# A change to a kernel

A Trainium2 kernel in Tile for eight cores. Each change is traced through the code before it is run; then its result is given, and at the end why.

## The inputs

From the reference program:

~~~python
D_MODEL = 1024
BATCH = 1
SEQ = 1024
DEPTH = 1
DEC_BATCH = 1
DEC_SEQ = 1024
PAST_LEN = 128
D_MIX = D_MODEL
MLA_HEADS = 4
NOPE_DIM = 128
ROPE_DIM = 64
V_DIM = 128
QK_DIM = NOPE_DIM + ROPE_DIM
Q_LORA = 256
KV_LORA = 128
ROPE_THETA = 10000.0
Q_BLOCK = 128
MLA_WIDTH = MLA_HEADS * V_DIM
FOURIER_WIDTH = D_MIX - MLA_WIDTH
F_GROUPS = 8
F_GROUP_DIM = FOURIER_WIDTH // F_GROUPS
D_IN = Q_LORA + KV_LORA + ROPE_DIM + FOURIER_WIDTH
D_FF = int(math.ceil(8 * D_MODEL / 3 / 256) * 256)
N_MOD = 6
EPS = 1e-6
kernel_name = "hybrid_mla_fnet_adaln_encoder"
_drawn_inputs = setup_float32
def setup_float32(seed: int = 0) -> dict:
    key = jax.random.key(0)
    ks = jax.random.split(key, 24)
    f32 = jnp.float32
    def nrm(k, shape, fan_in, mult=1.0):
        return jax.random.normal(k, shape, f32) * (mult * fan_in ** -0.5)
    def gain(k, shape):
        return 1.0 + 0.05 * jax.random.normal(k, shape, f32)
    return {
        "x_prompt": jax.random.normal(ks[0], (BATCH, SEQ, D_MODEL), f32),
        "x_sample": jax.random.normal(ks[1], (DEC_BATCH, DEC_SEQ, D_MODEL), f32),
        "c_prompt": jax.random.normal(ks[2], (BATCH, D_MODEL), f32),
        "c_sample": jax.random.normal(ks[3], (DEC_BATCH, D_MODEL), f32),
        "w_ada": nrm(ks[4], (DEPTH, D_MODEL, N_MOD * D_MODEL), D_MODEL, 0.5),
        "b_ada": 0.02 * jax.random.normal(ks[5], (DEPTH, N_MOD * D_MODEL), f32),
        "g_mix": gain(ks[6], (DEPTH, D_MODEL)),
        "w_in": nrm(ks[7], (DEPTH, D_MODEL, D_IN), D_MODEL),
        "g_q_lat": gain(ks[8], (DEPTH, Q_LORA)),
        "w_uq": nrm(ks[9], (DEPTH, Q_LORA, MLA_HEADS * QK_DIM), Q_LORA),
        "g_kv_lat": gain(ks[10], (DEPTH, KV_LORA)),
        "w_ukv": nrm(ks[11], (DEPTH, KV_LORA, MLA_HEADS * (NOPE_DIM + V_DIM)), KV_LORA),
        "w_four": nrm(ks[12], (DEPTH, F_GROUPS, F_GROUP_DIM, F_GROUP_DIM), F_GROUP_DIM),
        "w_out": nrm(ks[13], (DEPTH, D_MIX, D_MODEL), D_MIX),
        "g_ffn": gain(ks[14], (DEPTH, D_MODEL)),
        "w_gate": nrm(ks[15], (DEPTH, D_MODEL, D_FF), D_MODEL),
        "w_up": nrm(ks[16], (DEPTH, D_MODEL, D_FF), D_MODEL),
        "w_down": nrm(ks[17], (DEPTH, D_FF, D_MODEL), D_FF),
        "g_final": gain(ks[18], (D_MODEL,)),
    }
def setup_float32(seed=0):
    import zlib
    import numpy as np
    out = dict(_drawn_inputs(seed))
    spreads = {}
    factors = {'b_ada': 2.799,
     'g_mix': 6.41,
     'g_q_lat': 8.0,
     'w_uq': 3.144,
     'g_kv_lat': 8.0,
     'g_ffn': 3.898}
    for name, (base, spread) in spreads.items():
        noise = np.random.default_rng([zlib.crc32(name.encode()), seed]).standard_normal(out[name].shape)
        drawn = base * np.exp(spread * noise) if base else spread * noise
        out[name] = __import__('jax').numpy.asarray(drawn.astype(out[name].dtype))
    for name, factor in factors.items():
        out[name] = (out[name] * factor).astype(out[name].dtype)
    return out
def setup_inputs():
    return {k: jnp.asarray(v).astype(jnp.bfloat16) for k, v in setup_float32(0).items()}
~~~

## The kernel

This version passes the check below. Parts that the changes do not touch are left out, as marked.

~~~python
import math
import ml_dtypes
import numpy as np
import concourse.bass as bass
import concourse.tile as tile
from concourse import mybir
from concourse.libnrt import PhysicalAddress, get_dma_mask_from_physical, logical_to_physical_core_id
BF = mybir.dt.bfloat16
F32 = mybir.dt.float32
H = mybir.dt.float16
I32 = mybir.dt.int32
AF = mybir.ActivationFunctionType
ALU = mybir.AluOpType
AX = mybir.AxisListType
EPS = 1e-6
GROUP = [list(range(8))]
ALL8 = ("core_a", "core_b", "hbm")
NF = 22
SC = 1.0 / math.sqrt(192.0)
ON_ACT = ('C0', 'C3', 'C5', 'C6', 'C7', 'O0', 'O1', 'O2', 'O3', 'O5', 'O6', 'O7', 'ac0', 'ac1', 'cm', 'fc0', 'fc2', 'hh00', 'hh11', 'kc', 'kx1', 'qx1', 'wc0', 'yc1', 'ys0', 'ys1', 'zc0', 'zc1')
def input_shard_spec():
    return {
        "x_prompt": (None, ALL8, None),
        "x_sample": (None, ALL8, None),
        "c_prompt": (None, ALL8),
        "c_sample": (None, ALL8),
        "w_ada": (None, ALL8, None),
        "w_four": (None, ("core_b", "hbm"), None, None),
    }
def _consts():
    bf = ml_dtypes.bfloat16
    n = np.arange(512, dtype=np.float64)
    two_pi = 2 * np.pi / 1024.0
    def cols(step, first, m):
        th = two_pi * np.outer(n, first + step * np.arange(m))
        return np.stack([np.cos(th), np.sin(th)], axis=1).reshape(4, 128, 2 * m).transpose(1, 0, 2)
    tab = np.concatenate([cols(4, 0, 129)[:, 0:2].reshape(128, -1), cols(4, 2, 128)[:, 0:2].reshape(128, -1), cols(2, 1, 256).reshape(128, -1)], axis=1)
    i = np.arange(64)
    ph = 2 * np.pi * np.outer(i, i) / 64.0
    cc = np.zeros((128, 3, 128))
    for g in range(2):
        sl = slice(64 * g, 64 * g + 64)
        cc[sl, 0, sl] = np.cos(ph) / 256.0
        cc[sl, 1, sl] = np.sin(ph) / 256.0
        cc[sl, 2, sl] = -np.sin(ph) / 256.0
    inv = 1.0 / (10000.0 ** (np.arange(0, 64, 2, dtype=np.float64) / 64))
    ang = np.arange(1024, dtype=np.float64)[:, None] * inv[None, :]
    co, si = np.cos(ang), np.sin(ang)
    rk = np.concatenate([co, co, -si, si], axis=1).reshape(8, 128, 128).astype(np.float32)
    rq = np.zeros((8, 128, 2, 128), np.float32)
    cT = np.concatenate([co, co], axis=1).T
    sT = np.concatenate([-si, si], axis=1).T
    for r in range(8):
        for h in range(2):
            rq[r, 64 * h:64 * h + 64, 0] = cT[:, 128 * r:128 * r + 128]
            rq[r, 64 * h:64 * h + 64, 1] = sT[:, 128 * r:128 * r + 128]
    p = np.arange(128)
    return dict(
        same=(p[:, None] % 32 == p[None, :] % 32).astype(np.float32),
        ident=np.concatenate([np.eye(128).astype(bf).view(np.uint16), np.eye(128).astype(np.float16).view(np.uint16)], axis=1).view(np.float16),
        tab=np.ascontiguousarray(tab).astype(np.float16),
        cs=cc.reshape(128, 384).astype(np.float16),
        rkq=np.concatenate([rk, rq.reshape(8, 128, 256)], axis=2).astype(np.float16),
    )
def kernel(tc, ins, outs):
    nc = tc.nc
    K = {k: nc.inline_tensor(v, name="cst_" + k) for k, v in _consts().items()}
    V, A, G, T = nc.vector, nc.scalar, nc.gpsimd, nc.tensor
    KB = 1024
    with tc.sbuf_pool(name="sb", bufs=1) as sb, \
            tc.sbuf_pool(name="wk", bufs=2) as wk, \
            tc.sbuf_pool(name="mm", bufs=1) as mm, \
            tc.tile_pool(name="dr", bufs=1, space=bass.MemoryType.DRAM) as dr, \
            tc.psum_pool(name="psa", bufs=2) as psa, \
            tc.psum_pool(name="psb", bufs=4) as psb:
        def big():
            return psa.tile([128, 1024], F32, name="big", tag="big")
        def small(shape=(128, 512), dt=F32):
            return psb.tile(list(shape), dt, name="small", tag="small")
        size_of = {BF: 2, H: 2, F32: 4}
        cur = [0]
        def at(off, name, shape, dt):
            n = size_of[dt]
            for d in shape[1:]:
                n *= d
            cur[0] = off + (n + 31) // 32 * 32
            return mm.tile(list(shape), dt, name=name, offset=off)
        def nxt(name, shape, dt):
            return at(cur[0], name, shape, dt)
        wada = at(32 * KB, "wada", [128, 6144], BF)
        hT = at(44 * KB, "hT", [128, 8, 2, 128], H)
        win = at(16 * KB, "win", [128, 8, 960], BF)
        stg = nxt("stg", [128, 128], BF)
        w4 = nxt("w4", [128, 128], BF)
        wuq = at(48 * KB, "wuq", [128, 2, 768], BF)
        amat = nxt("amat", [128, 2, 4, 128], H)
        tr = [nxt("tr0", [128, 6, 128], H), nxt("tr1", [128, 6, 128], H)]
        qT = nxt("qT", [128, 2, 2, 128], H)
        qn = nxt("qn", [128, 2, 256], H)
        kvn = nxt("kvn", [128, 2, 2, 128], H)
        kvs = nxt("kvs", [128, 512], H)
        assert cur[0] <= 64 * KB
        tab = at(64 * KB, "tab", [128, 3076], H)
        assert cur[0] <= 73 * KB
        rkq = at(73 * KB, "rkq", [128, 384], H)
        fs = nxt("fs", [128, 8, 128], H)
        fa = nxt("fa", [128, 8, 128], H)
        uv = nxt("uv", [128, 2, 4, 128], H)
        pq = nxt("pq", [128, 2, 514], H)
        ys = nxt("ys", [128, 8, 128], H)
        qr = [nxt("qr0", [128, 4, 128], H), nxt("qr1", [128, 4, 128], H)]
        uu = nxt("uu", [128, 2, 2, 128], H)
        kt1 = nxt("kt1", [128, 2, 64], F32)
        kt2 = nxt("kt2", [128, 2, 64], F32)
        abm = nxt("abm", [128, 3, 128], H)
        cs = nxt("cs", [128, 3, 128], H)
        assert cur[0] <= 92 * KB, cur[0]
        vta = at(92 * KB, "vta", [128, 8, 256], H)
        wukv = at(100 * KB, "wukv", [128, 4, 256], BF)
        qab = nxt("qab", [128, 4, 2, 128], H)
        qpe = nxt("qpe", [128, 2, 2, 128], H)
        ya = nxt("ya", [128, 8, 128], H)
        qsw = nxt("qsw", [128, 2, 2, 128], H)
        assert cur[0] <= 108 * KB, cur[0]
        wout = at(108 * KB, "wout", [128, 8, 1024], BF)
        kva = at(124 * KB, "kva", [128, 8, 512], H)
        xs = at(132 * KB, "xs", [128, 2, 1024], BF)
        cc = cs
        rk, rq = rkq[:, 0:128], rkq[:, 128:384].rearrange("p (a b) -> p a b", a=2)
        PE_, SP_ = mybir.EngineType.PE, mybir.EngineType.SP
        order_cm = tc.manual_schedule(engines={PE_, SP_, mybir.EngineType.DVE, mybir.EngineType.Activation})
        order_cm.__enter__()
        def after(ins, dep):
            tc.add_manual_dep(ins.ins, dep.ins.name, mybir.DependencyInfo(mybir.DependencyClass.Sync, mybir.DependencyReason.DATA), reason="paced load")
            return ins
        pool_last = [None]
        def pool_chain(ins):
            if pool_last[0] is not None:
                tc.add_manual_dep(ins.ins, pool_last[0].ins.name, mybir.DependencyInfo(mybir.DependencyClass.NoSync, mybir.DependencyReason.DATA), reason="pool order")
            pool_last[0] = ins
            return ins
        def marker():
            t = wk.tile([1, 8], F32, name="mark", tag="mark", bufs=8)
            return pool_chain(G.memset(t[:], 0.0))
        def exchange(dst, src, pat, stream):
            with tc.collective(replica_groups=GROUP, shared_outs=[dst], sems=1, stream=stream) as cx:
                inc = cx.remote_dma_broadcast_einops(dst, src, remote_sem=cx.sems[0], **{pat[0]: pat[1]})
                cx.wait_inc(cx.sems[0], inc, acquire=[dst])
            pool_chain(cx.last_trigger)
            return marker()
        epst = sb.tile([128, 4], F32, name="epst")
        for j, n in enumerate((1024.0, 256.0, 128.0)):
            V.memset(epst[:, j:j + 1], n * EPS)
        def rsqrt(ss, n):
            r = wk.tile([128, ss.shape[1]], F32, name="rs", tag=f"rs{ss.shape[1]}", bufs=4)
            j = (1024.0, 256.0, 128.0).index(n)
            A.activation(r[:], ss, AF.Sqrt, bias=epst[:, j:j + 1])
            V.reciprocal(r[:], r[:])
            return r
        def rroot2(ss, n):
            ms = wk.tile([128, 1], F32, name="ms", tag="ms1", bufs=4)
            r = wk.tile([128, 1], F32, name="r", tag="r1", bufs=4)
            add = ss[:, 0:1]
            for j in range(1, ss.shape[1] - 1):
                t = wk.tile([128, 1], F32, name="msp", tag="msp", bufs=4)
                pool_chain(G.tensor_tensor(t[:], add, ss[:, j:j + 1], ALU.add))
                add = t[:]
            pool_chain(G.tensor_scalar(ms[:], ss[:, ss.shape[1] - 1:], add, n * EPS, ALU.add, ALU.add))
            pool_chain(G.tensor_tensor(r[:], ms[:], nhalf[:, 0:1], ALU.pow))
            return r
        def rroot(ss, n, width):
            r = wk.tile([128, width], F32, name="r", tag=f"r{width}", bufs=4)
            ms = wk.tile([128, width], F32, name="ms", tag=f"ms{width}", bufs=4)
            pool_chain(G.tensor_scalar(ms[:], ss, n * EPS, None, ALU.add))
            pool_chain(G.tensor_tensor(r[:], ms[:], nhalf[:, 0:width], ALU.pow))
            return r
        def scaled_copy(n, dst, src, scale):
            if n in ON_ACT:
                A.activation(dst, src, AF.Copy, scale=scale)
            else:
                V.tensor_scalar(dst, src, scale, None, ALU.mult)
        def copy(n, dst, src):
            if n in ON_ACT:
                A.activation(dst, src, AF.Copy)
            else:
                V.tensor_copy(dst, src)
        c2 = sb.tile([128, 2], BF, name="c2")
        nc.scalar.dma_start(c2[:, 0:1], ins["c_prompt"][:].rearrange("o p -> p o"))
        pool_chain(nc.gpsimd.dma_start(c2[:, 1:2], ins["c_sample"][:].rearrange("o p -> p o")))
        warm = sb.tile([1, 8], F32, name="warm")
        V.memset(warm[:], 0.0)
        A.activation(warm[:], warm[:], AF.Tanh)
        ids = sb.tile([128, 256], H, name="ids")
        idb, idt = ids[:, 0:128].bitcast(BF), ids[:, 128:256]
        nhalf = sb.tile([128, 4], F32, name="nhalf")
        V.memset(stg[:], 0.0)
        V.memset(nhalf[:], -0.5)
        V.memset(pq[:, 1, 512:514], 0.0)
        V.memset(w4[:], 0.0)
        for lo in range(0, 2048, 1024):
            nc.sync.dma_start(wada[:, lo:lo + 1024], ins["w_ada"][0][:, lo:lo + 1024])
        nc.sync.dma_start(xs[:, 0, :], ins["x_prompt"][0])
        nc.sync.dma_start(ids[:], K["ident"][:])
        nc.sync.dma_start(xs[:, 1, :], ins["x_sample"][0])
        def load_gains(which, eng):
            for row, nm, nr in which:
                eng.dma_start(stg[row:row + nr, :], ins[nm][0].rearrange("(a b) -> a b", b=128))
        load_gains(((0, "g_mix", 8), (19, "b_ada", 48)), nc.scalar)
        load_gains(((18, "g_kv_lat", 1), (8, "g_ffn", 8), (16, "g_q_lat", 2)), nc.sync)
        pid = G.partition_id()
        pool_chain(nc.gpsimd.dma_start(rkq[:], K["rkq"][bass.ds(pid, 1), :, :].rearrange("o p f -> (o p) f")))
        wsrc = ins["w_in"][0].rearrange("(k p) f -> p k f", p=128)
        def load_win(lo, hi, step):
            return [nc.sync.dma_start(win[:, k:k + step, lo:hi], wsrc[:, k:k + step, lo:hi]) for k in range(0, 8, step)]
        th = sb.tile([128, 2], F32, name="th")
        A.activation(th[:], c2[:], AF.Tanh, scale=0.5)
        scv = sb.tile([128, 2], H, name="scv")
        V.scalar_tensor_tensor(scv[:], th[:], 1.0, c2[:], ALU.add, ALU.mult)
        def matvec_psum(cts):
            p = small((128, 2 * len(cts)))
            for i, ct in enumerate(cts):
                T.matmul(p[:, 2 * i:2 * i + 2], lhsT=wada[:, ct * 128:(ct + 1) * 128], rhs=scv[:], start=True, stop=True)
            return p
        def matvec_copy(p, nm):
            m = sb.tile([128, p.shape[1]], F32, name=nm)
            V.tensor_scalar(m[:], p[:], 0.5, None, ALU.mult)
            return m
        def gather_cols(m):
            allm = sb.tile([128, 8, m.shape[1]], F32, name="all" + m.name)
            trig = exchange(allm[:], m[:], ("repeat", "R p f -> S p R f"), m.name)
            return allm, trig
        def total(allm):
            s = sb.tile([128, allm.shape[2] // 2, 2], F32, name="sum" + allm.name)
            V.tensor_reduce(s[:].rearrange("p a b -> p (a b)"), allm[:].rearrange("p r f -> p f r"), AX.X, ALU.add)
            return s
        def dummy(n):
            p = big()
            for _ in range(n):
                T.matmul(p[:, 0:512], lhsT=idt, rhs=wada[:, 0:512], start=True, stop=True)
        ssx = sb.tile([128, 3], F32, name="ssx")
        rx = []
        def x_scale(s):
            jnk = wk.tile([128, 1024], BF, name="jnk", tag="jnk", bufs=1)
            if s == 0:
                A.activation(jnk[:], xs[:, s, :], AF.Square, accum_out=ssx[:, 0:1])
                rx.append(rroot(ssx[:, 0:1], 1024.0, 1))
            else:
                A.activation(jnk[:, 0:512], xs[:, s, 0:512], AF.Square, accum_out=ssx[:, 1:2])
                jnv = wk.tile([128, 512], BF, name="jnv", tag="jnv", bufs=1)
                V.scalar_tensor_tensor(jnv[:], xs[:, s, 512:1024], 1.0, xs[:, s, 512:1024], ALU.mult, ALU.mult, accum_out=ssx[:, 2:3])
                rx.append(rroot2(ssx[:, 1:3], 1024.0))
        m1 = matvec_copy(matvec_psum(list(range(16))), "mc1")
        all1, trig1 = gather_cols(m1)
        after(load_win(256, 512, 2)[0], trig1)
        for k in range(2):
            nc.sync.dma_start(wuq[:, k, :], ins["w_uq"][0][k * 128:(k + 1) * 128, :])
        load_win(0, 256, 2)
        for h in range(2):
            nc.sync.dma_start(wukv[:, 2 * h:2 * h + 2, :].rearrange("p a b -> p (a b)"), ins["w_ukv"][0][:, h * 512:(h + 1) * 512])
        load_win(448 + 64, 960, 2)
        def load_ada2(los):
            return [nc.sync.dma_start(wada[:, lo + o:lo + o + 512], ins["w_ada"][0][:, lo + o:lo + o + 512]) for lo in los for o in (0, 512)]
        load_ada2((3072, 4096, 2048))
        x_scale(0)
        x_scale(1)
        pool_chain(nc.gpsimd.dma_start(w4[0:64, 0:64], ins["w_four"][0, 0]))
        pool_chain(nc.gpsimd.dma_start(w4[64:128, 64:128], ins["w_four"][0, 1]))
        def finish_mod(s, bcols, gcol, nm):
            sh = sb.tile([128, 16, 2], F32, name="mb" + nm)
            V.tensor_tensor(sh[:], s[:], bcols.unsqueeze(2).to_broadcast([128, 16, 2]), ALU.add)
            a = sb.tile([128, 8, 2], F32, name="a" + nm)
            V.scalar_tensor_tensor(a[:], sh[:, 8:16, :], 1.0, gcol.unsqueeze(2).to_broadcast([128, 8, 2]), ALU.add, ALU.mult)
            return a, sh
        def x_scaled(s):
            xn = wk.tile([128, 1024], H, name="xn", tag="xn")
            V.tensor_scalar(xn[:], xs[:, s, :], rx[s][:], 32.0, ALU.mult, ALU.mult)
            return xn
        NV = 5
        def x_turn(xn):
            p = (small((128, NV, 128), H), small((128, 8 - NV, 128), H))
            for k in range(8):
                T.transpose(p[int(k >= NV)][:, k % NV, :], xn[:, k * 128:(k + 1) * 128], idt)
            return p
        dummy(3)
        stg_p = small((128, 128), BF)
        T.transpose(stg_p[:], stg[:], idb)
        colv = sb.tile([128, 128], F32, name="colv")
        V.tensor_copy(colv[:], stg_p[:])
        xn0 = x_scaled(0)
        gmix, gffn, gq, gkv, bada = colv[:, 0:8], colv[:, 8:16], colv[:, 16:18], colv[:, 18:19], colv[:, 19:67]
        xt0 = x_turn(xn0)
        s1 = total(all1)
        xt1 = x_turn(x_scaled(1))
        a1, b1 = finish_mod(s1, bada[:, 0:16], gmix, "1")
        pp = {}
        def uq_turn(hp):
            p = pp["wt", hp] = psa.tile([128, 4, 128], BF, name="wt", tag="big")
            for i in range(2):
                h = 2 * hp + i
                T.transpose(p[:, 2 * i + 0, :], wuq[:, 0, h * 192:h * 192 + 128], idb)
                T.transpose(p[:, 2 * i + 1, :], wuq[:, 1, h * 192:h * 192 + 128], idb)
        uq_turn(0)
        uq_turn(1)
        for s, xt in enumerate((xt0, xt1)):
            for k in range(8):
                src = xt[int(k >= NV)][:, k % NV, :]
                if k >= NV:
                    A.activation(hT[:, k, s, :], src, AF.Identity, scale=a1[:, k, s:s + 1], bias=b1[:, k, s:s + 1])
                else:
                    V.tensor_scalar(hT[:, k, s, :], src, a1[:, k, s:s + 1], b1[:, k, s:s + 1], ALU.mult, ALU.add)
        zkv, zpe = small((128, 2, 128)), small((128, 2, 64))
        for s in range(2):
            for k in range(8):
                T.matmul(zkv[:, s, :], lhsT=hT[:, k, s, :], rhs=win[:, k, 256:384], start=(k == 0), stop=(k == 7))
                T.matmul(zpe[:, s, :], lhsT=hT[:, k, s, :], rhs=win[:, k, 384:448], start=(k == 0), stop=(k == 7))
        gkv_s = sb.tile([128, 1], F32, name="gkv_s")
        V.tensor_scalar(gkv_s[:], gkv, math.sqrt(128.0), None, ALU.mult)
        gqs = sb.tile([128, 2], F32, name="gqs")
        V.tensor_scalar(gqs[:], gq, 16.0 * SC, None, ALU.mult)
        kv4 = kva[:].rearrange("p r (a b) -> p r a b", a=4)
        def kv_squares():
            ssk = sb.tile([128, 2], F32, name="ssk")
            for s in range(2):
                jnk = wk.tile([128, 1024], BF, name="jnk", tag="jnk", bufs=1)
                A.activation(jnk[:, 0:128], zkv[:, s, :], AF.Square, accum_out=ssk[:, s:s + 1])
            pp["rkv"] = rroot(ssk[:], 128.0, 2)
        def rope_k():
            V.tensor_tensor(kt1[:], zpe[:], rk[:, 0:64].unsqueeze(1).to_broadcast([128, 2, 64]), ALU.mult)
            V.tensor_tensor(kt2[:, :, 0:32], zpe[:, :, 32:64], rk[:, 64:96].unsqueeze(1).to_broadcast([128, 2, 32]), ALU.mult)
            V.tensor_tensor(kt2[:, :, 32:64], zpe[:, :, 0:32], rk[:, 96:128].unsqueeze(1).to_broadcast([128, 2, 32]), ALU.mult)
            for d in range(2):
                V.tensor_tensor(kvn[:, 1, :, d * 64:d * 64 + 64], kt1[:], kt2[:], ALU.add)
        def kv_norm():
            for s in range(2):
                if "kn" in ON_ACT:
                    A.activation(kvn[:, 0, s, :], zkv[:, s, :], AF.Copy, scale=pp["rkv"][:, s:s + 1])
                else:
                    V.tensor_scalar(kvn[:, 0, s, :], zkv[:, s, :], pp["rkv"][:, s:s + 1], None, ALU.mult)
        def kv_turn():
            p = pp["kt"] = small((128, 4, 128), H)
            for s in range(2):
                for j in range(2):
                    T.transpose(p[:, 2 * s + j, :], kvn[:, j, s, :], idt)
        def kv_send():
            copy("kc", kvs[:], pp["kt"][:].rearrange("p a b -> p (a b)"))
            t = exchange(kva[:], kvs[:], ("repeat", "R p f -> S p R f"), "kva")
            exchange(vta[:], kvn[:, 0].rearrange("p s f -> p (s f)"), ("repeat", "R p f -> S p R f"), "vta")
            return t
        def q_latent():
            p = pp["zq"] = small((128, 2, 256))
            for s in range(2):
                for k in range(8):
                    T.matmul(p[:, s, :], lhsT=hT[:, k, s, :], rhs=win[:, k, 0:256], start=(k == 0), stop=(k == 7))
        def q_squares():
            ssq = sb.tile([128, 2], F32, name="ssq")
            for s in range(2):
                jnk = wk.tile([128, 1024], BF, name="jnk", tag="jnk", bufs=1)
                A.activation(jnk[:, 0:256], pp["zq"][:, s, :], AF.Square, accum_out=ssq[:, s:s + 1])
            pp["rq"] = rroot(ssq[:], 256.0, 2)
        def q_norm():
            for s in range(2):
                if "qn" in ON_ACT:
                    A.activation(qn[:, s, :], pp["zq"][:, s, :], AF.Copy, scale=pp["rq"][:, s:s + 1])
                else:
                    V.tensor_scalar(qn[:, s, :], pp["zq"][:, s, :], pp["rq"][:, s:s + 1], None, ALU.mult)
        def q_turn():
            p = pp["qt"] = small((128, 2, 2, 128), H)
            for s in range(2):
                for k in range(2):
                    T.transpose(p[:, k, s, :], qn[:, s, k * 128:(k + 1) * 128], idt)
        def q_gain():
            for k in range(2):
                V.tensor_scalar(qT[:, k], pp["qt"][:, k], gqs[:, k:k + 1], None, ALU.mult)
        def f_latent(s):
            p = pp["zf", s] = small()
            for k in range(8):
                T.matmul(p[:], lhsT=hT[:, k, s, :], rhs=win[:, k, 448:960], start=(k == 0), stop=(k == 7))
        def f_copy(s):
            copy(f"zc{s}", fs[:, 4 * s:4 * s + 4, :].rearrange("p a b -> p (a b)"), pp["zf", s][:])
        def uk_turn(hp):
            p = pp["kw", hp] = small((128, 2, 128), BF)
            for i in range(2):
                T.transpose(p[:, i, :], wukv[:, 2 * hp + i, 0:128], idb)
        def uq_copy(hp):
            copy(f"wc{hp}", tr[hp][:, 0:4, :], pp["wt", hp][:])
        def uk_copy(hp):
            copy(f"kx{hp}", tr[hp][:, 4:6, :], pp["kw", hp][:])
        def absorb(hp):
            p = pp["am", hp] = small((128, 2, 2, 128))
            for i in range(2):
                for k in range(2):
                    T.matmul(p[:, k, i, :], lhsT=tr[hp][:, 2 * i + k, :], rhs=tr[hp][:, 4 + i, :], start=True, stop=True)
        def absorb_copy(hp):
            copy(f"ac{hp}", amat[:, :, 2 * hp:2 * hp + 2, :], pp["am", hp][:])
        def q_absorbed(hp):
            p = pp["qa", hp] = small((128, 2, 256))
            for i in range(2):
                for k in range(2):
                    T.matmul(p[:, i, :], lhsT=amat[:, k, 2 * hp + i, :], rhs=qT[:, k].rearrange("p s t -> p (s t)"), start=(k == 0), stop=(k == 1))
        def q_absorbed_copy(hp):
            scaled_copy(f"qx{hp}", qab[:, 2 * hp:2 * hp + 2].rearrange("p h s t -> p (h s t)"), pp["qa", hp][:].rearrange("p a b -> p (a b)"), gkv_s[:])
        def q_rope(w):
            p = pp["wp", w] = small((128, 2, 256))
            n = 64 >> w
            for pr in range(2):
                for k in range(2):
                    for b in range(128 // n):
                        h, half = 2 * pr + b // (1 + w), b % (1 + w)
                        col = h * 192 + 128 + (32 * (1 - half) if w else 0)
                        T.matmul(p[b * n:b * n + n, pr, :], lhsT=wuq[:, k, col:col + n], rhs=qT[:, k].rearrange("p s t -> p (s t)"), start=(k == 0), stop=(k == 1))
        def q_rope_mul(w):
            V.tensor_tensor(qr[w][:], pp["wp", w][:].rearrange("p a (s t) -> p (a s) t", s=2), rq[:, w, :].unsqueeze(1).to_broadcast([128, 4, 128]), ALU.mult)
        def q_rope_add():
            V.tensor_tensor(qpe[:].rearrange("p a s t -> p (a s) t"), qr[0][:], qr[1][:], ALU.add)
        def q_swap():
            nc.scalar.dma_start(qsw[64:128], qpe[0:64])
            nc.scalar.dma_start(qsw[0:64], qpe[64:128])
        def mod2():
            pp["m2"] = matvec_psum(list(range(16, 48)))
        def channel_mats():
            p = pp["cw"] = small((128, 3, 128))
            for i in range(3):
                T.matmul(p[:, i, :], lhsT=cc[:, i, :], rhs=w4[:], start=True, stop=True)
        def quarter_loads():
            for d in range(4):
                nc.sync.dma_start(xsq[32 * d:32 * d + 32], ins["x_sample"][0].rearrange("(q t) f -> t q f", t=32)[:, :, 256 * d:256 * d + 256])
            nc.sync.dma_start(same[:], K["same"][:])
        x2 = sb.tile([128, 1, 1024], F32, name="x2")
        x2q = sb.tile([128, 4, 256], F32, name="x2q")
        xsq = mm.tile([128, 4, 256], BF, name="xsq", offset=96 * KB)
        gabq = sb.tile([128, 2, 256], H, name="gabq")
        same = sb.tile([128, 128], F32, name="same")
        h2T = sb.tile([128, 8, 2, 128], H, name="h2T")
        aT = sb.tile([128, NF, 2, 128], BF, name="aT")
        gab = sb.tile([128, 2, 1, 1024], H, name="gab")
        sps = {}
        prs, pts, rls = {}, {}, {}
        def scores(u):
            s, h = divmod(u, 4)
            sp = big()
            bp = 64 * (h % 2)
            for half in range(2):
                T.matmul(sp[:, half * 512:(half + 1) * 512], lhsT=qab[:, h, s, :], rhs=kv4[:, 4 * half:4 * half + 4, 2 * s, :], start=True, stop=False)
            for half in range(2):
                lo = bp if u < 2 else 64 * half
                q = qpe if lo == bp else qsw
                T.matmul(sp[:, half * 512:(half + 1) * 512], lhsT=q[lo:lo + 64, h // 2, s, :], rhs=kv4[lo:lo + 64, 4 * half:4 * half + 4, 2 * s + 1, :], start=False, stop=True)
            sps[u] = sp
        nbs, tps, pvs = {}, {}, {}
        def maxes(u):
            nbs[u] = wk.tile([128, 1], F32, name="nb", tag="nb", bufs=8)
            V.tensor_reduce(nbs[u][:], sps[u][:], AX.X, ALU.max, negate=True)
        def exps(u):
            prs[u] = wk.tile([128, 1024], H, name="pr", tag="pr", bufs=2)
            rls[u] = wk.tile([128, 1], F32, name="ls", tag="ls", bufs=8)
            A.activation(prs[u][:], sps[u][:], AF.Exp, bias=nbs[u][:], accum_out=rls[u][:])
        def transposes(u):
            tps[u] = small((128, 8, 128), H)
            for r in range(8):
                T.transpose(tps[u][:, r, :], prs[u][:, r * 128:(r + 1) * 128], idt)
        def copies(u):
            pts[u] = wk.tile([128, 8, 128], H, name="pt", tag="pt", bufs=2)
            copy(f"C{u}", pts[u][:], tps[u][:])
        def normed(u):
            rl = wk.tile([128, 1], F32, name="rl", tag="rl", bufs=4)
            V.reciprocal(rl[:], rls[u][:])
            V.tensor_scalar(prs[u][:], prs[u][:], rl[:], None, ALU.mult)
        def pv(u):
            s = u // 4
            pvs[u] = small((128, 128))
            for r in range(8):
                T.matmul(pvs[u][:], lhsT=vta[:, r, s * 128:(s + 1) * 128], rhs=pts[u][:, r, :], start=(r == 0), stop=(r == 7))
        def pv_copy(u):
            s, h = divmod(u, 4)
            if oTs[s] is None:
                oTs[s] = wk.tile([128, 4, 128], H, name="oT", tag="oT", bufs=2)
            scaled_copy(f"O{u}", oTs[s][:, h, :], pvs[u][:], gkv_s[:])
        yTs, oTs = [None, None], [None, None]
        def values(s):
            pp["va", s] = small((128, 4, 128))
            for h in range(4):
                T.matmul(pp["va", s][:, h, :], lhsT=wukv[:, h, 128:256], rhs=oTs[s][:, h, :], start=True, stop=True)
        def values_copy(s):
            yTs[s] = wk.tile([128, 4, 128], H, name="yT", tag="yT", bufs=2)
            copy(f"yc{s}", yTs[s][:], pp["va", s][:])
        ss2 = [sb.tile([128, 2 + 2 * s], F32, name=f"ss2{s}") for s in range(2)]
# ... lines 487 to 500 left out
        def gated(s, half):
            if s == 0:
                c = slice(half * 512, (half + 1) * 512)
                V.tensor_tensor(x2[:, 0, c], pp["o", s, half][:], gab[:, 0, s, c], ALU.mult)
            else:
                V.tensor_tensor(x2q[:, 2 * half:2 * half + 2], pp["o", s, half][:].rearrange("p (a b) -> p a b", a=2), gabq[:, 0, :].unsqueeze(1).to_broadcast([128, 2, 256]), ALU.mult)
        def residual(s, half):
            if s == 0:
                c = slice(half * 512, (half + 1) * 512)
                V.tensor_tensor(x2[:, 0, c], x2[:, 0, c], xs[:, s, c], ALU.add)
            else:
                c = slice(2 * half, 2 * half + 2)
                V.tensor_tensor(x2q[:, c], x2q[:, c], xsq[:, c], ALU.add)
        def squares(s, half):
            jnk = wk.tile([128, 1024], BF, name="jnk", tag="jnk", bufs=1)
            if s == 0:
                c = slice(half * 512, (half + 1) * 512)
                A.activation(jnk[:, 0:512], x2[:, 0, c], AF.Square, accum_out=ss2[s][:, half:half + 1])
            else:
                for q in (2 * half, 2 * half + 1):
                    A.activation(jnk[:, 256 * q:256 * q + 256], x2q[:, q], AF.Square, accum_out=ss2[s][:, q:q + 1])
        def norm2_q():
            pp["qs"] = small((128, 4))
            T.matmul(pp["qs"][:], lhsT=same[:], rhs=ss2[1][:], start=True, stop=True)
        def norm2_r():
            ms = sb.tile([128, 4], F32, name="msq")
            r = pp["r2"] = sb.tile([128, 4], F32, name="r2q")
            V.tensor_scalar(ms[:], pp["qs"][:], 1024.0 * EPS, None, ALU.add)
            pool_chain(G.tensor_tensor(r[:], ms[:], nhalf[:], ALU.pow))
        xns = [None, None]
        def norm2_x(s):
            xns[s] = wk.tile([128, 1024], H, name="xn", tag="xn")
            if s == 0:
                r2 = rroot2(ss2[s][:], 1024.0)
                V.tensor_scalar(xns[s][:], x2[:, 0, :], r2[:], 32.0, ALU.mult, ALU.mult)
            else:
                r2 = pp["r2"]
                for q in range(4):
                    V.tensor_scalar(xns[s][:, 256 * q:256 * q + 256], x2q[:, q, :], r2[:, q:q + 1], 32.0, ALU.mult, ALU.mult)
        def norm2_t(s, half):
            pp["nt", s, half] = small((128, 4, 128), H)
            for j in range(4):
                k = 4 * half + j if s == 0 else 2 * j + half
                T.transpose(pp["nt", s, half][:, j, :], xns[s][:, k * 128:(k + 1) * 128], idt)
        def norm2_h(s, half):
            p = pp["nt", s, half]
            for j in range(4):
                k = 4 * half + j if s == 0 else 2 * j + half
                src, dst = p[:, j, :], h2T[:, k, s, :]
                if s == 1:
                    src, dst = p[:, :, 32 * j:32 * j + 32], dst.rearrange("p (a b) -> p a b", a=4)
                if f"hh{s}{half}" in ON_ACT:
                    A.activation(dst, src, AF.Identity, scale=a2[:, k, s:s + 1], bias=b2[:, k, s:s + 1])
                else:
                    V.tensor_scalar(dst, src, a2[:, k, s:s + 1], b2[:, k, s:s + 1], ALU.mult, ALU.add)
        DFT = ((0, 2, 129, 0, 0, 4), (516, 2, 128, 1, 2, 4), (1028, 4, 256, 2, 1, 2))
        def half_sums(i):
            if i == 0:
                V.tensor_tensor(uv[:, 0], fa[:, 0:4, :], fa[:, 4:8, :], ALU.add)
                V.tensor_tensor(uu[:, 0], uv[:, 0, 0:2, :], uv[:, 0, 2:4, :], ALU.add)
                V.tensor_tensor(uu[:, 1], uv[:, 0, 0:2, :], uv[:, 0, 2:4, :], ALU.subtract)
            else:
                V.tensor_tensor(uv[:, 1], fa[:, 0:4, :], fa[:, 4:8, :], ALU.subtract)
        def fourier_a(i):
            base, nj, m, src, _, _ = DFT[i]
            p = pp["fa", i] = small((128, 2, m))
            for w in range(2):
                for j in range(nj):
                    lh = uv[:, 1, j, :] if src == 2 else uu[:, src, j, :]
                    c = base + (2 * j + w) * m
                    T.matmul(p[:, w, :], lhsT=lh, rhs=tab[:, c:c + m], start=(j == 0), stop=(j == nj - 1))
        def fourier_ac(i):
            _, _, m, _, first, step = DFT[i]
            copy(f"fc{i}", pq[:, :, first:first + step * (m - 1) + 1:step], pp["fa", i][:])
        def fourier_b(half):
            p = pp["fb", half] = small()
            if half == 0:
                rp, rs_ = pq[:, 0, 0:512], pq[:, 1, 0:512]
            else:
                rp, rs_ = pq[:, 0, 512:0:-1], pq[:, 1, 512:0:-1]
            T.matmul(p[:], lhsT=abm[:, 0, :], rhs=rp, start=True, stop=False)
            T.matmul(p[:], lhsT=abm[:, 2 if half == 0 else 1, :], rhs=rs_, start=False, stop=True)
        def fourier_bc(half):
            copy(f"ys{half}", ys[:, 4 * half:4 * half + 4, :].rearrange("p a b -> p (a b)"), pp["fb", half][:])
        NCH = 11
        gsrc = ins["w_gate"][0].rearrange("(k p) f -> p k f", p=128)
        usrc = ins["w_up"][0].rearrange("(k p) f -> p k f", p=128)
        wd = [None] * NF
        def load_wd(lo, hi):
            for f in range(lo, hi):
                wd[f] = mm.tile([128, 1024], BF, name=f"wd{f}", offset=(88 + 2 * f) * KB)
                for h in range(2):
                    nc.sync.dma_start(wd[f][:, h * 512:(h + 1) * 512], ins["w_down"][0, f * 128:(f + 1) * 128, h * 512:(h + 1) * 512])
        sgs, gps, ups, tgs = {}, {}, {}, {}
        def ffn_in(s, f0, wi):
            n = min(4, NF - f0)
            p = small()
            for i in range(n):
                for k in range(8):
                    T.matmul(p[:, i * 128:(i + 1) * 128], lhsT=gu[(f0 + i) // 2][:, wi, k, ((f0 + i) % 2) * 128:((f0 + i) % 2 + 1) * 128], rhs=h2T[:, k, s, :], start=(k == 0), stop=(k == 7))
            return p, n * 128
        def gate_t(s, f0):
            gp, w = gps[s, f0]
            t = tgs[s, f0] = wk.tile([128, 512], F32, name="tg", tag="tg")
            A.activation(t[:, 0:w], gp[:, 0:w], AF.Tanh, scale=0.5)
        def gate_s(s, f0):
            gp, w = gps[s, f0]
            sgs[s, f0] = wk.tile([128, 512], H, name="sg", tag="sg")
            V.scalar_tensor_tensor(sgs[s, f0][:, 0:w], tgs[s, f0][:, 0:w], 1.0, gp[:, 0:w], ALU.add, ALU.mult)
        def gate(s, f0):
            gps[s, f0] = ffn_in(s, f0, 0)
        def up(s, f0):
            ups[s, f0] = ffn_in(s, f0, 1)
        def act(s, f0):
            p, w = ups[s, f0]
            V.tensor_tensor(aT[:, f0:f0 + w // 128, s, :], sgs[s, f0][:, 0:w].rearrange("p (a b) -> p a b", b=128), p[:, 0:w].rearrange("p (a b) -> p a b", b=128), ALU.mult)
        def gate_up(s, f0):
            gate(s, f0)
            gate_t(s, f0)
            gate_s(s, f0)
            up(s, f0)
            act(s, f0)
        def finish2():
            mb = sb.tile([128, 32, 2], F32, name="mb2")
            mf = mb[:].rearrange("p a b -> p (a b)")
            h4 = sb.tile([128, 4, 64], F32, name="h4")
            pool_chain(G.tensor_tensor(h4[:], all2[:, 0:4, :], all2[:, 4:8, :], ALU.add))
            pool_chain(G.tensor_tensor(h4[:, 0:2], h4[:, 0:2, :], h4[:, 2:4, :], ALU.add))
            pool_chain(G.tensor_tensor(mf, h4[:, 0, :], h4[:, 1, :], ALU.add))
            pool_chain(G.tensor_tensor(mb[:], mb[:], bada[:, 16:48].unsqueeze(2).to_broadcast([128, 32, 2]), ALU.add))
            a = sb.tile([128, 8, 2], F32, name="a2")
            gac = sb.tile([128, 2, 2, 8], H, name="gac")
            pool_chain(G.tensor_copy(gac[:, 0], mb[:, 0:8, :].rearrange("p c s -> p s c")))
            pool_chain(G.tensor_scalar(gac[:, 1], mb[:, 24:32, :].rearrange("p c s -> p s c"), 0.5, None, ALU.mult))
            pool_chain(G.tensor_tensor(a[:], mb[:, 16:24, :], gffn.unsqueeze(2).to_broadcast([128, 8, 2]), ALU.mult))
            pool_chain(G.tensor_tensor(a[:], a[:], gffn.unsqueeze(2).to_broadcast([128, 8, 2]), ALU.add))
            return a, mb[:, 8:16, :], gac
        def gate_rows(gac):
            p = pp["gt"] = small((32, 128), H)
            T.transpose(p[:], gac[:].rearrange("p i s c -> p (i s c)"), idt)
        def gate_rows_out():
            gr = sb.tile([32, 128], H, name="gr")
            copy("gc", gr[:], pp["gt"][:])
            gd = dr.tile([32, 128], H, name="gd")
            pool_chain(G.dma_start(gd[:], gr[:]))
            gate_row(gd, 0)
            return gd
        def gate_row(gd, i):
            row = gd[16 * i:16 * i + 8, :].rearrange("a b -> (a b)").rearrange("(o d) -> o d", o=1)
            pool_chain(G.dma_start(gab[:, i, 0, :], row.to_broadcast([128, 1024])))
        def gate_quarters(gd):
            for d in range(4):
                for i in range(2):
                    r = 16 * i + 8 + 2 * d
                    row = gd[r:r + 2, :].rearrange("a b -> (a b)").rearrange("(o d) -> o d", o=1)
                    pool_chain(G.dma_start(gabq[32 * d:32 * d + 32, i, :], row.to_broadcast([32, 256])))
        def loads2():
            d = load_ada2((5120,))
            after(d[0], trigk)
            nc.sync.dma_start(cs[:].rearrange("p a b -> p (a b)"), K["cs"][:])
            for lo, hi in ((0, 516), (516, 1028), (1028, 1540), (1540, 2052), (2052, 2564), (2564, 3076)):
                nc.sync.dma_start(tab[:, lo:hi], K["tab"][:, lo:hi])
            wo = ins["w_out"][0].rearrange("(k p) f -> p k f", p=128)
            for k in (4, 5, 6, 7, 0, 1, 2, 3):
                for h in range(2):
                    nc.sync.dma_start(wout[:, k, h * 512:(h + 1) * 512], wo[:, k, h * 512:(h + 1) * 512])
            quarter_loads()
        gu = {}
# ... lines 669 to 717 left out
        gu.update({j: mm.tile([128, 2, 8, 256], BF, name=f"gu{j}", offset=8 * KB * j) for j in range(2)})
        for j in range(2):
            for i, sr in enumerate((gsrc, usrc)):
                for k in range(0, 8, 2):
                    d = nc.sync.dma_start(gu[j][:, i, k:k + 2, :], sr[:, k:k + 2, j * 256:(j + 1) * 256])
        half_sums(1)
        maxes(2)
# ... lines 725 to 756 left out
        gu.update({j: mm.tile([128, 2, 8, 256], BF, name=f"gu{j}", offset=8 * KB * j) for j in range(2, NCH)})
        for j in range(2, NCH):
            for i, sr in enumerate((gsrc, usrc)):
                for k in range(0, 8, 2):
                    d = nc.sync.dma_start(gu[j][:, i, k:k + 2, :], sr[:, k:k + 2, j * 256:(j + 1) * 256])
                    if i + k == 0 and j == 2:
                        after(d, trigy)
# ... lines 764 to 840 left out
        gas = sb.tile([128, 1024], H, name="gas")
        pool_chain(G.dma_start(gas[:], gd[24:32, :].rearrange("a b -> (a b)").rearrange("(o d) -> o d", o=1).to_broadcast([128, 1024])))
        act(0, 0)
        gate_s(0, 4)
# ... lines 845 to 858 left out
        gfin = sb.tile([128, 1024], BF, name="gfin")
        gfq = sb.tile([128, 256], BF, name="gfq")
        gfr = ins["g_final"][:].rearrange("(o d) -> o d", o=1)
        nc.sync.dma_start(gfin[:], gfr.to_broadcast([128, 1024]))
        for d in range(4):
            nc.sync.dma_start(gfq[32 * d:32 * d + 32], gfr[:, 256 * d:256 * d + 256].to_broadcast([32, 256]))
        wds = {}
        def gated_wd(lo, hi):
            for f in range(lo, hi):
                wds[f] = mm.tile([128, 1024], BF, name=f"wds{f}", offset=(2 * f if f < 16 else 32 + 2 * f) * KB)
                V.tensor_tensor(wds[f][:], wd[f][:], gas[:], ALU.mult)
# ... lines 870 to 873 left out
        gf32 = gfin
        V.tensor_scalar(gf32[:], gfin[:], 32.0, None, ALU.mult)
        V.tensor_scalar(gfq[:], gfq[:], 32.0, None, ALU.mult)
        NOUT = 4
        def deliver(fo, yo, nm):
# ... lines 879 to 894 left out
        fo0 = mm.tile([128, NOUT, 8, 1024 // NOUT], BF, name="fo0", offset=32 * KB)
        pool_chain(G.memset(fo0[:].rearrange("p q r f -> p (q r f)"), 0.0))
        foq = []
        for q in range(4):
            fo = mm.tile([128, 1, 8, 256], BF, name=f"foq{q}", offset=(48 + 4 * q) * KB)
            pool_chain(G.memset(fo[:].rearrange("p q r f -> p (q r f)"), 0.0))
            foq.append(fo)
        PIECES = ((0, 512), (512, 384), (896, 128))
        def down_prompt():
            ss = wk.tile([128, 3], F32, name="ss3", tag="ss3")
            xg = mm.tile([128, 1024], F32, name="xg", offset=132 * KB)
            for i, (lo, w) in enumerate(PIECES):
                c = slice(lo, lo + w)
                o = small()
                for f in range(NF):
                    T.matmul(o[:, 0:w], lhsT=aT[:, f, 0, :], rhs=wd[f][:, c], start=(f == 0), stop=(f == NF - 1))
                t = wk.tile([128, 512], F32, name="tm", tag="tg")
                V.tensor_tensor(t[:, 0:w], o[:, 0:w], gab[:, 1, 0, c], ALU.mult)
                V.tensor_tensor(x2[:, 0, c], t[:, 0:w], x2[:, 0, c], ALU.add)
                jnk = wk.tile([128, 1024], BF, name="jnk", tag="jnk", bufs=1)
                A.activation(jnk[:, 0:w], x2[:, 0, c], AF.Square, accum_out=ss[:, i:i + 1])
                V.tensor_tensor(xg[:, c], x2[:, 0, c], gf32[:, c], ALU.mult)
            r2 = rroot2(ss[:], 1024.0)
            yo = wk.tile([128, 1024], BF, name="yo", tag="xn")
            V.tensor_scalar(yo[:, 0:640], xg[:, 0:640], r2[:], None, ALU.mult)
            A.activation(yo[:, 640:1024], xg[:, 640:1024], AF.Copy, scale=r2[:])
            deliver(fo0, yo, "fo0")
            w = 1024 // NOUT
            for q in range(NOUT):
                nc.sync.dma_start(outs[0][0].rearrange("(r p) f -> p r f", p=128)[:, :, q * w:(q + 1) * w], fo0[:, q])
        dq = {}
        def down_quarter(q, lo, hi):
            if lo == 0 and q < 3:
                dq[q] = small((128, 256))
            for f in range(lo, hi):
                for d in range(4):
                    T.matmul(dq[q][32 * d:32 * d + 32, :], lhsT=aT[:, f, 1, 32 * q:32 * q + 32], rhs=(wds if q >= 2 else wd)[f][:, 256 * d:256 * d + 256], start=(f == 0 and q < 3), stop=(f == NF - 1))
        ssq4 = sb.tile([128, 4], F32, name="ssq4")
        xgq = {}
        xlast = sb.tile([128, 256], F32, name="xlast")
        xhl = sb.tile([128, 2, 256], BF, name="xhl")
        def split_residual():
            V.tensor_copy(xhl[:, 0, :], x2q[:, 3])
            V.tensor_tensor(xhl[:, 1, :], x2q[:, 3], xhl[:, 0, :], ALU.subtract)
        def add_residual():
            dq[3] = small((128, 256))
            for i in range(2):
                for d in range(4):
                    g = slice(32 * d, 32 * d + 32)
                    T.matmul(dq[3][g, :], lhsT=idb[g, g], rhs=xhl[g, i, :], start=(i == 0), stop=False)
        def finish_quarter(q):
            jnk = wk.tile([128, 1024], BF, name="jnk", tag="jnk", bufs=1)
            if q < 3:
                t = dq[q]
                if q < 2:
                    t = wk.tile([128, 512], F32, name="tm", tag="tg")
                    V.tensor_tensor(t[:, 0:256], dq[q][:], gabq[:, 1, :], ALU.mult)
                V.tensor_tensor(x2q[:, q], t[:, 0:256], x2q[:, q], ALU.add)
                xgq[q] = x2q[:, q]
            else:
# ... lines 955 to 959 left out
        def send_quarter(q):
# ... lines 961 to 963 left out
            yo = wk.tile([128, 1024], BF, name="yo", tag="xn")
            if q < 3:
                V.scalar_tensor_tensor(yo[:, 0:256], xgq[q], r[:], gfq[:], ALU.mult, ALU.mult)
            else:
                V.tensor_scalar(yo[:, 0:256], xgq[q], r[:], None, ALU.mult)
            deliver(foq[q], yo, f"foq{q}")
            dst = outs[1][0].rearrange("(r q t) f -> q t r f", r=8, t=32)[q]
            for d in range(4):
                nc.sync.dma_start(dst[:, :, 256 * d:256 * d + 256], foq[q][32 * d:32 * d + 32, 0])
        split_residual()
        gated_wd(12, 16)
# ... lines 975 to 992 left out
        send_quarter(3)
        order_cm.__exit__(None, None, None)
~~~

## The check

Each version is built for the chip and then run in the instruction-level simulator with its race detector on. The run must end, and the outputs must be finite and agree with the reference within bounds. A version can fail by a data race, a semaphore race, a deadlock, NaN or inf, wrong values, a read of memory that it has not written, or a refusal by the build. The simulator fills memory that was never written with NaN and refuses most reads of bytes that still belong to an earlier tile. Tile gives a tile its slot at its first write; tiles of one tag take their slots in the order in which the code first writes them, while other ready work may be reordered; a deadlock over slots is found when the kernel is built. The race detector takes semaphore waits and drains, with what follows from them, as order. Queue order serves between TensorE's matmuls and transposes, except in the row-tile case below; on another engine it does not order a compute instruction's write after an earlier compute instruction's read, whatever the distance. It also counts as data races, when nothing orders them, two engines on one PSUM bank and 32-partition quadrant, reads included; two matmuls from different row tiles of one tiling mode into one bank and quadrant; and two Pool instructions in which different Q7 cores both read or both write the same 16 partitions, the cores being counted from each operand's start partition. A wait on an engine's compute instruction covers its earlier compute instructions. Most reads of SBUF or PSUM bytes last written under another tensor's name are refused, padding included.

## Change 1, to the kernel above

~~~diff
--- before.py
+++ after.py
@@ -171,8 +171,7 @@
         def rroot(ss, n, width):
             r = wk.tile([128, width], F32, name="r", tag=f"r{width}", bufs=4)
             ms = wk.tile([128, width], F32, name="ms", tag=f"ms{width}", bufs=4)
-            pool_chain(G.tensor_scalar(ms[:], ss, n * EPS, None, ALU.add))
-            pool_chain(G.tensor_tensor(r[:], ms[:], nhalf[:, 0:width], ALU.pow))
+            pool_chain(G.tensor_scalar(r[:], ss, n * EPS, -0.5, ALU.add, ALU.pow))
             return r
         def scaled_copy(n, dst, src, scale):
             if n in ON_ACT:
@@ -185,8 +184,10 @@
             else:
                 V.tensor_copy(dst, src)
         c2 = sb.tile([128, 2], BF, name="c2")
+        nc.sync.dma_start(wada[:, 0:1024], ins["w_ada"][0][:, 0:1024])
         nc.scalar.dma_start(c2[:, 0:1], ins["c_prompt"][:].rearrange("o p -> p o"))
-        pool_chain(nc.gpsimd.dma_start(c2[:, 1:2], ins["c_sample"][:].rearrange("o p -> p o")))
+        nc.sync.dma_start(c2[:, 1:2], ins["c_sample"][:].rearrange("o p -> p o"))
+        nc.sync.dma_start(wada[:, 1024:2048], ins["w_ada"][0][:, 1024:2048])
         warm = sb.tile([1, 8], F32, name="warm")
         V.memset(warm[:], 0.0)
         A.activation(warm[:], warm[:], AF.Tanh)
@@ -197,15 +198,13 @@
         V.memset(nhalf[:], -0.5)
         V.memset(pq[:, 1, 512:514], 0.0)
         V.memset(w4[:], 0.0)
-        for lo in range(0, 2048, 1024):
-            nc.sync.dma_start(wada[:, lo:lo + 1024], ins["w_ada"][0][:, lo:lo + 1024])
         nc.sync.dma_start(xs[:, 0, :], ins["x_prompt"][0])
         nc.sync.dma_start(ids[:], K["ident"][:])
         nc.sync.dma_start(xs[:, 1, :], ins["x_sample"][0])
         def load_gains(which, eng):
             for row, nm, nr in which:
                 eng.dma_start(stg[row:row + nr, :], ins[nm][0].rearrange("(a b) -> a b", b=128))
-        load_gains(((0, "g_mix", 8), (19, "b_ada", 48)), nc.scalar)
+        load_gains(((0, "g_mix", 8), (19, "b_ada", 48)), nc.sync)
         load_gains(((18, "g_kv_lat", 1), (8, "g_ffn", 8), (16, "g_q_lat", 2)), nc.sync)
         pid = G.partition_id()
         pool_chain(nc.gpsimd.dma_start(rkq[:], K["rkq"][bass.ds(pid, 1), :, :].rearrange("o p f -> (o p) f")))
~~~

### Trace

1. The hunks, in order.
   - `rroot`: two Pool instructions become one `G.tensor_scalar(r[:], ss, n * EPS, -0.5, ALU.add, ALU.pow)`. `ms` is still created but never written.
   - The `wada` columns 0:1024 load moves above the `c2` loads, on SP.
   - `c2[:, 1:2]` moves from the Pool queue, where it was in `pool_chain`, to SP. The `wada` 1024:2048 load follows it.
   - The old `wada` loop is removed.
   - The `g_mix` and `b_ada` loads into `stg` move from the Activation queue to SP.
   No PSUM bank, shape or explicit semaphore changes.

2. `rroot`, values. Before, `ms = ss + n*EPS` and `r = ms ** nhalf`, where `V.memset(nhalf[:], -0.5)` fills `nhalf`. Now `(ss + n*EPS) ** -0.5` is formed in one pass. The operand order is (in op0 s0) op1 s1, the order that `V.tensor_scalar(..., 32.0, ALU.mult, ALU.mult)` and `rroot2`'s add, add use. The base is a sum of squares plus a positive constant: 1024e-6 for x, 128e-6 for kv and 256e-6 for q. It is positive, so the power is finite. The result is fp32 in both forms.

3. `rroot`, operands. The inputs are `ssx[:, 0:1]`, `ssk[:]` and `ssq[:]`, SBUF fp32 tiles written by `accum_out` of Activation. Nothing lies in PSUM, so GpSimd may read them. Widths are 1, 2 and 2, matching `r`. Is a `pow` with an immediate legal on Pool? Printed lines show Pool executing `ALU.pow` in `tensor_tensor`, and Pool executing a two-operation `tensor_scalar` with an immediate second operand (`rroot2`). The combination is not printed elsewhere, and the Trainium skill does not say whether it is refused. That the author kept a constant tile for the exponent leaves this open as a build risk; no printed line refuses it.

4. `rroot`, order. The old pair had a dependence from `ms` to `r` on Pool. That dependence disappears along with its intermediate. The new instruction reads all of `ss`, so Tile's tracking makes it wait for the Activation writes of both columns. Readers of `r` are `x_scaled(0)`, `kv_norm` and `q_norm`, on the Vector engine, and they depend on the one writer. Core k both reads and writes its own partitions, starting at 0, so no two Pool cores share 16 partitions.

5. Does the unwritten `ms` block a slot? For width 1 its tag is `ms1`, shared with `rroot2`, with `bufs=4`. A tile gets a slot at its first write. This one has no write, so it takes none, and later `rroot2` tiles still have four slots. For width 2, tag `ms2` has no written tile from `kv_squares` or `q_squares`. Nothing reads `ms` either, so there is no read of unwritten memory. The tag `r1` still sees one tile per call in the same order.

6. `wada`. The two pieces 0:1024 and 1024:2048 cover the same 2048 columns as the loop `range(0, 2048, 1024)`. `matvec_psum(list(range(16)))` reads columns 0 to 2047, the last being `15*128` to 2048. `dummy` reads 0:512. All are written first. Later `load_ada2((3072, 4096, 2048))` begins at column 2048, so it is disjoint. At 32 KB the tile ends at 44 KB, where `hT` starts.

7. `c2`. Column 0 comes from the Activation queue and column 1 from SP, both bf16 with no cast, so HWDGE may carry them. The copies write disjoint columns. `A.activation(th[:], c2[:], ...)` reads both, and `scv` reads both again; each needs both completions, which Tile waits for. Does the SP order create a wait cycle? The first three SP transfers have no prior producer, so SP proceeds.

8. The Pool chain. With `c2` gone, `pool_last[0]` is `None` until the `rkq` load, which `pool_chain` handles by its `is not None` test. `pid = G.partition_id()` precedes that load in the code as before. No later instruction names the removed DMA.

9. The gains. `V.memset(stg[:], 0.0)` is traced before the loads. Rows 0-7, 19-66, 18, 8-15 and 16-17 cover 0-66 without overlap. Each load follows the memset by a tracked write-after-write dependence. SP then waits on a Vector memset that is ahead of any Vector work depending on these loads: it precedes `scv`, `m1` and `colv`. No cycle forms. The paced `after(load_win(256, 512, 2)[0], trig1)` comes later on SP, and `trig1` needs `m1`, which needs `wada` and `c2`, both issued earlier on SP. That closes the possible deadlock.

10. `T.transpose(stg_p[:], stg[:], idb)` depends on all five loads and the memset, whichever queue carries them. The parts of the kernel that are left out do not define any changed access.

11. Weighing: no race, deadlock or unwritten read follows. The riskiest new access is the fused Pool `add`/`pow`; its data order closes through its dependence on `accum_out=ssx[:, 0:1]` and its siblings. What stays open is builder acceptance of `pow` with an immediate on Pool, so a build refusal is the main alternative. The forecast is a pass, with moderate confidence.

Verdict before the run: it passes the check (chance of passing: 63 in 100).

### Result

The version was refused by the build.

~~~text
AssertionError: tensor_scalar on nc.gpsimd: op0=add and op1=pow must each be one of bypass, add, subtract, mult, max, min, is_equal, is_gt, is_ge, is_le, is_lt, the Pool engine's TENSOR_SCALAR op set (neuron-cc: NCC_IXCG966 "Instruction engine check failed (Pool)"; a bit-vector op pair is a Vector-engine-only form there, NCC_IBIR766). not_equal and the bit-vector ops run on nc.vector.tensor_scalar; divide, pow, mod and abs_max on neither engine's tensor_scalar
~~~

## Trying a fix

Step 3 of the trace found the place and left it open: Pool's `pow` is printed only in `tensor_tensor`. The message's op0=add and op1=pow belong to `rroot`'s fused `G.tensor_scalar`; pow is outside Pool's TENSOR_SCALAR set, and on Vector's too. The exponent must come from `nhalf` through `tensor_tensor`.

~~~diff
--- before.py
+++ after.py
@@ -172,5 +172,6 @@
             r = wk.tile([128, width], F32, name="r", tag=f"r{width}", bufs=4)
             ms = wk.tile([128, width], F32, name="ms", tag=f"ms{width}", bufs=4)
-            pool_chain(G.tensor_scalar(r[:], ss, n * EPS, -0.5, ALU.add, ALU.pow))
+            pool_chain(G.tensor_scalar(ms[:], ss, n * EPS, None, ALU.add))
+            pool_chain(G.tensor_tensor(r[:], ms[:], nhalf[:, 0:width], ALU.pow))
             return r
         def scaled_copy(n, dst, src, scale):
~~~

The add alone is in the Pool set, and `tensor_tensor` with pow is the form that `rroot2` uses, so the refusal goes. `ms` is written again, with 4 slots per tag as in the passing kernel. The moved loads of `wada`, `c2` and `stg` stay and have not yet been checked by a run: SP's longer queue waits only on early Vector memsets, so no cycle is expected. A second hidden fault is the small remaining risk. Chance of passing: 90 in 100.

The patched version passed the check.

The run confirms that the refusal is gone and that the moved loads pass beside the repair; the patched version was not run on a chip. It cures the fault and gives up the one-instruction `rroot`. The inverse root need not be taken through `nhalf`: the printed `rsqrt` takes it with `AF.Sqrt` and `V.reciprocal`. SP does not wait "only on early Vector memsets" either: `after(load_win(256, 512, 2)[0], trig1)` waits for the Pool memset of `marker()`, which is queued behind the exchange's last trigger; it does not wait for the exchanged data to arrive.

## Why change 1 failed

Each operation of an instruction has to be in the set which that instruction accepts on its engine; the build's assertion applies this rule to `op0` and `op1` of Pool's `tensor_scalar`, and names no condition on operand values, widths or order. Before the change an add-only `tensor_scalar` wrote `ms`, and the power ran in a different instruction, with its exponent read from the tile that `V.memset(nhalf[:], -0.5)` fills.

The trace in hindsight. Step 3 found the risk but closed with "no printed line refuses it", and step 11 turned that open question into a forecast of a pass. It joined two separate facts, Pool running `ALU.pow` in `tensor_tensor` and Pool running a two-operation `tensor_scalar`, as if an operation legal in one instruction were legal in the other. The kernel before the change gave strong hints only: `rroot`, `rroot2` and `norm2_r` all take the power by `tensor_tensor` against `nhalf`, although `rroot2` already uses a two-operation `tensor_scalar` with an immediate. Step 3 noticed the constant tile and gave it too little weight.

Step 2 is arithmetically sound but could not matter, as no program was built. Step 9 has one slip: it says that `wada` and `c2` are both issued earlier on SP, but `c2[:, 0:1]` is issued by `nc.scalar.dma_start`. That load also comes before the paced load in the code and waits on no producer, so the absence of a cycle stands, and the patched version passed with the moved loads in place.

To carry over. When a change moves an operation into another instruction or onto another engine, check it against the set that the new instruction accepts on that engine; `pow` working in Pool's `tensor_tensor` does not make it legal there. A constant tile kept where an immediate would serve is a reason to suspect such a limit.
